# Windowed-pool stage split into column ranges and started earlier, a fourth retention staging buffer, and a split final normalisation at the kernel tail

A Trainium2 kernel in raw Bass for eight cores, reviewed for correctness before it was run.

## The reference

~~~python
import math
import jax, jax.numpy as jnp
from jax import lax
import numpy as np
D_MODEL = 2048
BATCH = 8
SEQ = 2048
DEPTH = 1
MIX_WIDTH = D_MODEL
POOL_WIDTH = D_MODEL // 2
POOL_WINDOWS = (2, 4, 8, 16)
POOL_GROUP = POOL_WIDTH // len(POOL_WINDOWS)
RET_WIDTH = MIX_WIDTH - POOL_WIDTH
RET_HEADS = 4
RET_HEAD_DIM = RET_WIDTH // RET_HEADS
RET_CHUNK = 128
ROPE_BASE = 10000.0
D_FF = -(-8 * D_MODEL // (3 * 256)) * 256
IN_WIDTH = POOL_WIDTH + 4 * RET_WIDTH
N_MOD = 6
EPS = 1e-6
kernel_name = 'hybrid_pool_retention_encoder_block'
def rmsnorm(x, g):
    xf = x.astype(jnp.float32)
    y = xf * lax.rsqrt(jnp.mean(xf * xf, axis=-1, keepdims=True) + EPS)
    return (y * g.astype(jnp.float32)).astype(x.dtype)
def rotary(t):
    S, dh = t.shape[2], t.shape[3]
    half = dh // 2
    inv = 1.0 / (ROPE_BASE ** jnp.linspace(0.0, 1.0, half, dtype=jnp.float32))
    ang = jnp.arange(S, dtype=jnp.float32)[:, None] * inv[None, :]
    cos, sin = jnp.cos(ang), jnp.sin(ang)
    t1, t2 = t[..., :half], t[..., half:]
    return jnp.concatenate([t1 * cos - t2 * sin, t1 * sin + t2 * cos], axis=-1)
def multi_scale_pool(u):
    S = u.shape[1]
    t = jnp.arange(S)
    outs = []
    for gi, w in enumerate(POOL_WINDOWS):
        ug = u[..., gi * POOL_GROUP:(gi + 1) * POOL_GROUP].astype(jnp.float32)
        cs = jnp.concatenate([jnp.zeros_like(ug[:, :1]), jnp.cumsum(ug, axis=1)], axis=1)
        lo = jnp.clip(t - w // 2, 0, S)
        hi = jnp.clip(t + w // 2, 0, S)
        total = cs[:, hi] - cs[:, lo]
        count = (hi - lo).astype(jnp.float32)[None, :, None]
        outs.append(total / count - ug)
    return jnp.concatenate(outs, axis=-1)
def retention_one_direction(q, k, v, log_gamma, include_diag):
    B, H, S, dh = q.shape
    C = RET_CHUNK
    n = S // C
    qc = q.reshape(B, H, n, C, dh)
    kc = k.reshape(B, H, n, C, dh)
    vc = v.reshape(B, H, n, C, dh)
    i = jnp.arange(C)
    diff = (i[:, None] - i[None, :]).astype(jnp.float32)
    mask = diff >= 0 if include_diag else diff > 0
    lg = log_gamma[:, None, None]
    dmat = jnp.where(mask, jnp.exp(jnp.where(mask, diff, 0.0) * lg), 0.0)
    scores = jnp.einsum('bhnid,bhnjd->bhnij', qc, kc) * dmat[None, :, None]
    inner = jnp.einsum('bhnij,bhnjd->bhnid', scores, vc)
    k_decay = jnp.exp((C - 1 - i).astype(jnp.float32)[None, :] * log_gamma[:, None])
    q_decay = jnp.exp((i + 1).astype(jnp.float32)[None, :] * log_gamma[:, None])
    chunk_decay = jnp.exp(C * log_gamma)
    def step(state, qkv):
        q_, k_, v_ = qkv
        cross = jnp.einsum('bhid,bhde->bhie', q_, state) * q_decay[None, :, :, None]
        state = state * chunk_decay[None, :, None, None] + jnp.einsum(
            'bhjd,bhje->bhde', k_ * k_decay[None, :, :, None], v_)
        return state, cross
    xs = (jnp.moveaxis(qc, 2, 0), jnp.moveaxis(kc, 2, 0), jnp.moveaxis(vc, 2, 0))
    state0 = jnp.zeros((B, H, dh, dh), jnp.float32)
    _, cross = lax.scan(step, state0, xs)
    cross = jnp.moveaxis(cross, 0, 2)
    return (inner + cross).reshape(B, H, S, dh)
def setup_inputs(seed: int = 0) -> dict:
    key = jax.random.key(seed)
    ks = jax.random.split(key, 20)
    f32 = jnp.float32
    L = DEPTH
    def nrm(k, shape, fan_in):
        return jax.random.normal(k, shape, f32) * (fan_in ** -0.5)
    base = np.log(-np.log(1.0 - 2.0 ** (-5.0 - np.arange(RET_HEADS)))).astype(np.float32)
    return {
        'x': jax.random.normal(ks[0], (BATCH, SEQ, D_MODEL), f32),
        'c': jax.random.normal(ks[1], (BATCH, D_MODEL), f32),
        'w_ada': nrm(ks[2], (L, D_MODEL, N_MOD * D_MODEL), D_MODEL),
        'b_ada': 0.02 * jax.random.normal(ks[3], (L, N_MOD * D_MODEL), f32),
        'norm1_g': 1.0 + 0.02 * jax.random.normal(ks[4], (L, D_MODEL), f32),
        'w_in': nrm(ks[5], (L, D_MODEL, IN_WIDTH), D_MODEL),
        'pool_w': nrm(ks[6], (L, len(POOL_WINDOWS), POOL_GROUP, POOL_GROUP), POOL_GROUP),
        'pool_scale': 1.0 + 0.02 * jax.random.normal(ks[7], (L, POOL_WIDTH), f32),
        'ret_decay_fwd': jnp.asarray(base)[None, :] + 0.05 * jax.random.normal(ks[8], (L, RET_HEADS), f32),
        'ret_decay_bwd': jnp.asarray(base)[None, :] + 0.05 * jax.random.normal(ks[9], (L, RET_HEADS), f32),
        'w_out': nrm(ks[10], (L, MIX_WIDTH, D_MODEL), MIX_WIDTH),
        'norm2_g': 1.0 + 0.02 * jax.random.normal(ks[11], (L, D_MODEL), f32),
        'w_gate': nrm(ks[12], (L, D_MODEL, D_FF), D_MODEL),
        'w_up': nrm(ks[13], (L, D_MODEL, D_FF), D_MODEL),
        'w_down': nrm(ks[14], (L, D_FF, D_MODEL), D_FF),
        'final_g': 1.0 + 0.02 * jax.random.normal(ks[15], (D_MODEL,), f32),
    }
def reference(x, c, w_ada, b_ada, norm1_g, w_in, pool_w, pool_scale, ret_decay_fwd,
              ret_decay_bwd, w_out, norm2_g, w_gate, w_up, w_down, final_g):
    B, S, D = x.shape
    H, dh = RET_HEADS, RET_HEAD_DIM
    c_act = jax.nn.silu(c)
    def to_heads(t):
        return t.reshape(B, S, H, dh).transpose(0, 2, 1, 3).astype(jnp.float32)
    for l in range(DEPTH):
        mod = (c_act @ w_ada[l] + b_ada[l])[:, None, :]
        sh1, sc1, g1, sh2, sc2, g2 = jnp.split(mod, N_MOD, axis=-1)
        h = rmsnorm(x, norm1_g[l]) * (1.0 + sc1) + sh1
        proj = h @ w_in[l]
        o = POOL_WIDTH
        u_pool = proj[..., :o]
        q = proj[..., o:o + RET_WIDTH]
        k = proj[..., o + RET_WIDTH:o + 2 * RET_WIDTH]
        v = proj[..., o + 2 * RET_WIDTH:o + 3 * RET_WIDTH]
        g = proj[..., o + 3 * RET_WIDTH:]
        pooled = multi_scale_pool(u_pool).reshape(B, S, len(POOL_WINDOWS), POOL_GROUP)
        pool_out = jnp.einsum('bsgc,gcd->bsgd', pooled, pool_w[l].astype(jnp.float32))
        pool_out = (pool_out.reshape(B, S, POOL_WIDTH) * pool_scale[l]).astype(x.dtype)
        qh = rotary(to_heads(q)) * (dh ** -0.5)
        kh = rotary(to_heads(k))
        vh = to_heads(v)
        lg_f = -jnp.exp(ret_decay_fwd[l].astype(jnp.float32))
        lg_b = -jnp.exp(ret_decay_bwd[l].astype(jnp.float32))
        ret_f = retention_one_direction(qh, kh, vh, lg_f, True)
        ret_b = jnp.flip(retention_one_direction(
            jnp.flip(qh, 2), jnp.flip(kh, 2), jnp.flip(vh, 2), lg_b, False), 2)
        ret = ret_f + ret_b
        ret = ret * lax.rsqrt(jnp.mean(ret * ret, axis=-1, keepdims=True) + EPS)
        ret = ret.transpose(0, 2, 1, 3).reshape(B, S, RET_WIDTH).astype(x.dtype)
        ret_out = jax.nn.silu(g) * ret
        mixed = jnp.concatenate([pool_out, ret_out], axis=-1) @ w_out[l]
        x = x + g1 * mixed
        h2 = rmsnorm(x, norm2_g[l]) * (1.0 + sc2) + sh2
        ffn = (jax.nn.silu(h2 @ w_gate[l]) * (h2 @ w_up[l])) @ w_down[l]
        x = x + g2 * ffn
    return rmsnorm(x, final_g)
~~~

## The kernel before

This version passed the check below.

Parts that the change does not touch are left out, as marked.

~~~python
import numpy as np
import concourse.bass as bass
import concourse.mybir as mybir
from concourse.bass_utils import run_bass_kernel_spmd
F32 = mybir.dt.float32
BF16 = mybir.dt.bfloat16
U8 = mybir.dt.uint8
ALU = mybir.AluOpType
AF = mybir.ActivationFunctionType
S = 2048
D = 2048
KC = 16
DFF = 5632
NFC = 44
INW = 5120
CH = 128
NCH = 16
NH = 4
DH = 256
EPS = 1e-6
NCORES = 8
class Buf:
# ... lines 23 to 37 left out
class DSem:
    def __init__(self, nc, name):
        self.h = nc.alloc_semaphore(name)
        self.val = 0
class Sched:
    ENG = ("pe", "act", "dve", "pool", "sp")
    def __init__(self, nc):
        self.nc = nc
        self.sem = {e: nc.alloc_semaphore("eng_" + e) for e in self.ENG}
# ... lines 47 to 54 left out
    def _deps(self, e, reads, writes):
        need = {}
        def add(tok):
            if tok is None:
                return
# ... lines 60 to 111 left out
    def barrier(self, skip=(), skip_dsems=()):
        toks = [(self.sem[e], self.cnt[e]) for e in self.ENG if self.cnt[e] > 0]
        toks += [(d.h, d.val) for d in self.dsems if d.val > 0 and d not in skip_dsems]
        for e in self.ENG:
# ... lines 116 to 118 left out
            for s, v in toks:
# ... lines 120 to 124 left out
                self.seen[e][k] = v
                waits.append((s, v))
            def emit(eng, waits=waits):
                for ws, wv in waits:
# ... lines 129 to 153 left out
class Arena:
    def __init__(self, nc, nbytes):
        self.t = nc.alloc_sbuf_tensor("arena", [128, nbytes], U8)
        self.n = nbytes
        self.off = 0
    def take(self, n):
        o = self.off
        self.off += (n + 63) // 64 * 64
        assert self.off <= self.n, f"SBUF arena overflow {self.off}>{self.n}"
        return o
    def at(self, off, shape, dtype, parts=128):
        esz = 2 if dtype == BF16 else 4
        ne = int(np.prod(shape))
# ... lines 167 to 172 left out
        return ap
    def alloc(self, shape, dtype, parts=128):
        esz = 2 if dtype == BF16 else 4
        return self.at(self.take(int(np.prod(shape)) * esz), shape, dtype, parts)
LN16 = -2.772588722239781
def build_nc():
    nc = bass.Bass("TRN2", target_bir_lowering=False)
    Buf.ranged = []
    def din(name, shape, dt=F32):
        return nc.dram_tensor(name, shape, dt, kind="ExternalInput").ap()
# ... lines 183 to 202 left out
    out = nc.dram_tensor("out", [S, D], F32, kind="ExternalOutput").ap()
    catT = nc.dram_tensor("catT", [8, 128, KC - 2, 256], BF16).ap()
    sc = Sched(nc)
    ar = Arena(nc, 207 * 1024)
    PS = [nc.alloc_psum_tensor(f"ps{i}", [128, 512], F32) for i in range(8)]
    PB = [Buf(f"psb{i}") for i in range(8)]
    NDS = 6
    NWS = 0
    wsc = nc.dram_tensor("wsc", [NWS + 4 * NDS, 128, 4096], BF16).ap()
    x1d = nc.dram_tensor("x1d", [S, D], F32).ap()
    h2d = nc.dram_tensor("h2d", [NCH, 128, KC * 128], BF16).ap()
    actd = nc.dram_tensor("actd", [4, 128, NFC * 512], BF16).ap()
# ... lines 215 to 219 left out
    def precast_down(i):
        db, jg = i // NDS, i % NDS
        sid = NWS + i
        nj = min(8, NFC - jg * 8)
        sc.dma("pool", d_pred, wsc[sid][:, 0:nj * 512], w_down[db][:, jg * 4096:jg * 4096 + nj * 512], writes=[B_wsc[sid]])
    ident = ar.alloc((128,), BF16)
    tmpf = ar.alloc((128,), F32)
    epsb = ar.alloc((1,), F32)
    onef = ar.alloc((1,), F32)
    a1 = ar.alloc((KC,), F32)
    a2 = ar.alloc((KC,), F32)
    g1n_sb = ar.alloc((KC,), F32)
    g2n_sb = ar.alloc((KC,), F32)
    psc_sb = ar.alloc((8,), F32)
    cT_sb = ar.alloc((KC,), F32)
    cact = ar.alloc((KC,), BF16)
    bT = ar.alloc((6, KC), F32)
    modT = ar.alloc((6, KC), F32)
    macc = ar.alloc((2, 2), F32)
    stat = ar.alloc((64,), F32)
    ssq = ar.alloc((16,), F32)
    kd = ar.alloc((8,), F32)
    cdec = ar.alloc((8,), F32)
    dec_sb = ar.alloc((8,), F32)
    lg = ar.alloc((8,), F32)
    edge_sb = ar.alloc((4, 2, 8), F32)
    etmp = ar.alloc((16,), F32)
    mrow0 = ar.alloc((256,), F32, parts=1)
    B_ident, B_gn, B_psc, B_cT, B_bT = Buf("ident"), Buf("gn"), Buf("psc"), Buf("cT"), Buf("bT")
    B_small, B_cact, B_dec, B_T = Buf("small"), Buf("cact"), Buf("dec"), Buf("tables")
    B_modT = [Buf(f"modT{v}") for v in range(6)]
    B_stats = [Buf(f"stat{i}") for i in range(16)]
    statc = [0]
    o_W = [ar.take(8192) for _ in range(3)]
    o_X = ar.take(16384)
    o_hT = ar.take(65536)
    o_KV0 = ar.take(16384)
    o_CS = ar.take(8192)
    o_RT = ar.take(6144)
    o_TAB = ar.take(6144)
    o_MISC = ar.take(3 * 1024 + 4096 + 2048 + 512 + 2048 + 1024 + 2048)
    o_KV1 = ar.take(16384)
    o_SG = ar.take(8192)
    o_SB = ar.take(16384)
    o_QT = ar.take(8192)
    peak = ar.off
    def slot(name, off):
# ... lines 267 to 272 left out
            flat, B_, d_ = self.slots[self.n % len(self.slots)]
            self.n += 1
            sc.dma("pool", d_, flat[:, 0:n], src_ap, reads=reads, writes=[B_])
            return flat, B_
    sW = [slot(f"w{i}", o_W[i]) for i in range(3)]
    sA = [slot(f"a{i}", o_X + i * 8192) for i in range(2)]
    def v3(b):
        return lambda ap: ap.rearrange("p (a b) -> p a b", b=b)
    v256, v512 = v3(256), v3(512)
    sc.dma("sp", sc.dsem("dcT"), cT_sb, cT, writes=[B_cT])
    sc.dma("sp", sc.dsem("dident"), tmpf, identf, writes=[B_ident])
    sc.op("act", lambda e: e.activation(out=cact, in_=cT_sb, func=AF.Silu), reads=[B_cT], writes=[B_cact])
    sc.op("dve", lambda e: e.memset(epsb, EPS), writes=[B_small])
    sc.op("dve", lambda e: e.memset(onef, 1.0), writes=[B_small])
    sc.op("dve", lambda e: e.tensor_copy(out=ident, in_=tmpf), reads=[B_ident], writes=[B_small])
    mrows = [(mrow0, Buf("mrow0"))]
    mctr = [0]
    def mod_slab(ring, v, cb, bank, loaded=None, then=None):
        slab, bs = ring.load(w_ada[v * 8 + cb]) if loaded is None else loaded.pop(0)
        slab = v256(slab)
        rowb, Br = mrows[mctr[0] % len(mrows)]
        mctr[0] += 1
        pb = PB[bank]
        def fn(e):
            ins = None
            for kc in range(KC):
                ins = e.matmul(PS[bank][0:1, 0:256], lhsT=cact[:, kc:kc + 1], rhs=slab[:, kc, :],
                               start=(kc == 0), stop=(kc == KC - 1))
            return ins
        sc.op("pe", fn, reads=[bs, B_cact], writes=[pb])
        sc.op("act", lambda e: e.activation(out=rowb, in_=PS[bank][0:1, 0:256], func=AF.Copy), writes=[pb, Br])
        if then is not None:
            then()
        yield
        def fn2(e):
            ins = None
            for i in range(2):
                ins = e.matmul(PS[bank][:, i:i + 1], lhsT=rowb[0:1, i * 128:(i + 1) * 128], rhs=onef[0:1, 0:1],
                               start=True, stop=True)
            return ins
        sc.op("pe", fn2, reads=[Br, B_small], writes=[pb])
        sc.op("dve", lambda e: e.tensor_tensor(out=modT[:, v, 2 * cb:2 * cb + 2], in0=PS[bank][:, 0:2],
                                              in1=bT[:, v, 2 * cb:2 * cb + 2], op=ALU.add),
              reads=[B_bT], writes=[pb, B_modT[v]])
    c_bc = ar.at(o_X + 12288, (D,), BF16)
# ... lines 318 to 336 left out
    def bcast_row(v, dst, dst_buf, banks):
        for q_ in range(4):
# ... lines 339 to 347 left out
            sc.op("act", lambda e, q_=q_, bank=bank: e.activation(out=dst[:, q_ * 512:(q_ + 1) * 512], in_=PS[bank][:, :], func=AF.Copy),
                  writes=[PB[bank], dst_buf])
    def stat_slot():
        s_ = statc[0] % 16
        statc[0] += 1
# ... lines 353 to 361 left out
    NXT = 4
# ... lines 363 to 366 left out
    L = S + 16
    LB = (L * 4 + 63) // 64 * 64
# ... lines 369 to 375 left out
    PT = [PS[4][:, :].bitcast(BF16), PS[5][:, :].bitcast(BF16)]
# ... lines 377 to 423 left out
    B_ab1 = Buf("ab1")
    sc.op("dve", lambda e: e.scalar_tensor_tensor(out=a1, in0=modT[:, 1, :], scalar=1.0, in1=g1n_sb, op0=ALU.add, op1=ALU.mult),
          reads=[B_modT[1], B_gn], writes=[B_ab1])
    del mrows[1:]
    def scale_tile(t):
        for kc in range(KC):
            t_ = hT[t][:, kc, :]
            rd = [B_ab1] + (B_hTa if kc < 8 else B_hTb)[t * 4:t * 4 + 4]
            if kc % 3 == 2:
                sc.op("act", lambda e, t_=t_, kc=kc: e.activation(out=t_, in_=t_, func=AF.Copy, scale=a1[:, kc:kc + 1]), reads=rd, writes=[B_ht[t][kc]])
            else:
                sc.op("dve", lambda e, t_=t_, kc=kc: e.tensor_scalar(out=t_, in0=t_, scalar1=a1[:, kc:kc + 1], scalar2=None, op0=ALU.mult),
                      reads=rd, writes=[B_ht[t][kc]])
    def shift_tile(t):
        for kc in range(KC):
            t_ = hT[t][:, kc, :]
            if kc % 3 == 2:
                sc.op("act", lambda e, t_=t_, kc=kc: e.activation(out=t_, in_=t_, func=AF.Identity, bias=b1[:, kc:kc + 1]), reads=[B_modT[0]], writes=[B_ht[t][kc]])
            else:
                sc.op("dve", lambda e, t_=t_, kc=kc: e.tensor_scalar(out=t_, in0=t_, scalar1=b1[:, kc:kc + 1], scalar2=None, op0=ALU.add),
                      reads=[B_modT[0]], writes=[B_ht[t][kc]])
    kvT, B_k, B_v = [], [], []
    for s_, o_ in enumerate((o_KV0, o_KV1)):
        kvT.append((ar.at(o_, (2, S), BF16), ar.at(o_ + 8192, (NCH, DH), BF16)))
        B_k.append(Buf(f"k{s_}", o_, 8192))
        B_v.append(Buf(f"v{s_}", o_ + 8192, 8192))
    B_kt = [[Buf(f"k{s_}t{t}") for t in range(4)] for s_ in range(2)]
    B_vn = [[Buf(f"v{s_}n{n}") for n in range(NCH)] for s_ in range(2)]
    csb = [ar.at(o_CS + i * 4096, (2, 512), F32) for i in range(2)]
    B_cs = [Buf(f"cs{i}", o_CS + i * 4096, 4096) for i in range(2)]
    d_cs = [sc.dsem(f"dcs{i}") for i in range(2)]
    rt = [ar.at(o_RT + i * 2048, (512,), F32) for i in range(3)]
    B_rt = [Buf(f"rt{i}", o_RT + i * 2048, 2048) for i in range(3)]
    DmT = ar.at(o_TAB, (4, 128), F32)
    rowfb = ar.at(o_TAB + 2048, (4, 2, 128), F32)
    B_tabm = Buf("tabm", o_TAB, 6144)
    upad = [ar.at(o_, (L,), F32) for o_ in o_up]
    B_up = [Buf(f"up{i}", o_up[i], LB) for i in range(4)]
    sa, B_sa = ar.at(o_sa, (L,), F32), Buf("sa", o_sa, LB)
    sb, B_sb = ar.at(o_sb, (L,), F32), Buf("sb", o_sb, LB)
    pooledT = ar.at(o_po, (2, S), BF16)
    B_pooled = [Buf(f"pooled{f_}", o_po + f_ * 4096, 4096) for f_ in range(2)]
    NSTG = 2
    stg = [ar.at(o_stg + i * 2048, (2, 2, 256), BF16) for i in range(NSTG)]
    B_stg = [Buf(f"stg{i}", o_stg + i * 2048, 2048) for i in range(NSTG)]
    d_stg = [sc.dsem(f"dstg{i}") for i in range(NSTG)]
    pw = [ar.at(o_pw + i * 1024, (2, 256), BF16) for i in range(2)]
    B_pw = [Buf(f"pw{i}", o_pw + i * 1024, 1024) for i in range(2)]
    d_pw = [sc.dsem(f"dpw{i}") for i in range(2)]
    B_edge, B_etmp = Buf("edge"), Buf("etmp")
    qT = ar.at(o_QT, (2, S), BF16)
    sgT = ar.at(o_SG, (2, S), BF16)
    Sb_all = ar.at(o_SB, (NCH, 512), BF16)
    o3 = [o_MISC]
    def mview(shape, dt, name):
        esz = 2 if dt == BF16 else 4
        n = int(np.prod(shape)) * esz
        o_ = o3[0]
        o3[0] += n
        return ar.at(o_, shape, dt), Buf(name, o_, n)
    def mviews(k, shape, dt, name):
        r_ = [mview(shape, dt, name + str(i)) for i in range(k)]
        return [a_ for a_, _ in r_], [b_ for _, b_ in r_]
    Sf, B_Sf = mviews(2, (512,), BF16, "Sf")
    S32, B_S32 = mviews(2, (512,), F32, "S32")
    kdt2, B_kdt = mviews(2, (2, DH), BF16, "kdt")
    PTm, B_PTm = mviews(2, (128,), BF16, "PTm")
    qfb, B_qfb = mviews(2, (2, 2, 128), BF16, "qfb")
    retn, B_retn = mviews(2, (DH,), BF16, "retn")
    rstg, B_rstg = mviews(3, (2, 256), BF16, "rstg")
    assert o3[0] <= o_KV1
    d_rstg = [sc.dsem(f"drstg{n}") for n in range(3)]
    B_qR = Buf("qR", o_QT, 8192)
    B_sgR = Buf("sgR", o_SG, 8192)
    B_SbR = Buf("SbR", o_SB, 16384)
    B_qT = [Buf(f"qT{t}") for t in range(4)]
    B_sg = [Buf(f"sg{t}") for t in range(4)]
    B_Sb = [Buf(f"Sb{n}") for n in range(NCH)]
    PTb = {b_: PS[b_][:, :].bitcast(BF16) for b_ in (3, 7)}
    cm = ar.at(o_CS, (514,), F32)
    B_cm = Buf("cm", o_CS, 2112)
    B_kd = Buf("kd")
    ttmps = [rt[i][:, 0:128] for i in range(2)]
    ttc = [0]
    def small_loads():
        sc.dma("sp", sc.dsem("dedge"), edge_sb.rearrange("p a b c -> p (a b c)"), edge, writes=[B_edge])
        sc.dma("sp", sc.dsem("ddec"), dec_sb, decay, writes=[B_dec])
        sc.dma("sp", d_misc[2], g2n_sb, g2n, writes=[B_gn])
        sc.dma("sp", d_misc[3], psc_sb, pscale, writes=[B_psc])
        sc.dma("sp", sc.dsem("dcm"), cm, cmat, writes=[B_cm])
    def tables():
        sc.op("act", lambda e: e.activation(out=lg, in_=dec_sb, func=AF.Exp), reads=[B_dec], writes=[B_T])
        sc.op("dve", lambda e: e.tensor_scalar(out=lg, in0=lg, scalar1=-1.0, scalar2=None, op0=ALU.mult), writes=[B_T])
        sc.op("act", lambda e: e.activation(out=cdec, in_=lg, func=AF.Exp, scale=128.0), writes=[B_T])
        Am, Bm, rF, rB = cm[:, 0:128], cm[:, 128:256], cm[:, 256:384], cm[:, 384:512]
        cF, cB = cm[:, 512:513], cm[:, 513:514]
        def tmp():
            i = ttc[0] % 2
            ttc[0] += 1
            return ttmps[i], B_rt[i]
        for h in range(NH):
            lf = lg[:, h:h + 1]
            lb = lg[:, 4 + h:5 + h]
            tt_, Bt = tmp()
            sc.op("dve", lambda e, lf=lf, tt_=tt_: e.tensor_scalar(out=tt_, in0=Am, scalar1=lf, scalar2=LN16, op0=ALU.mult, op1=ALU.add),
                  reads=[B_cm, B_T], writes=[Bt])
            sc.op("dve", lambda e, lb=lb, tt_=tt_: e.scalar_tensor_tensor(out=tt_, in0=Bm, scalar=lb, in1=tt_, op0=ALU.mult, op1=ALU.add),
                  reads=[B_cm, B_T], writes=[Bt])
            sc.op("act", lambda e, h=h, tt_=tt_: e.activation(out=DmT[:, h, :], in_=tt_, func=AF.Exp), reads=[Bt], writes=[B_tabm])
            yield
            for w_, (row, l_) in enumerate(((rF, lf), (rB, lb))):
                tt_, Bt = tmp()
                sc.op("dve", lambda e, row=row, l_=l_, tt_=tt_: e.tensor_scalar(out=tt_, in0=row, scalar1=l_, scalar2=LN16, op0=ALU.mult, op1=ALU.add),
                      reads=[B_cm, B_T], writes=[Bt])
                sc.op("act", lambda e, h=h, w_=w_, tt_=tt_: e.activation(out=rowfb[:, h, w_, :], in_=tt_, func=AF.Exp), reads=[Bt], writes=[B_tabm])
                yield
            for w_, (col, l_) in enumerate(((cF, lf), (cB, lb))):
                tt_, Bt = tmp()
                sc.op("dve", lambda e, col=col, l_=l_, tt_=tt_: e.tensor_tensor(out=tt_[:, 0:1], in0=col, in1=l_, op=ALU.mult), reads=[B_cm, B_T], writes=[Bt])
                sc.op("act", lambda e, h=h, w_=w_, tt_=tt_: e.activation(out=kd[:, 4 * w_ + h:4 * w_ + h + 1], in_=tt_[:, 0:1], func=AF.Exp), reads=[Bt], writes=[B_kd])
                yield
    rdT = [B_T, B_kd, B_tabm]
    win_order = [("p", 3), ("p", 2), ("p", 1), ("p", 0)]
# ... lines 547 to 560 left out
    def prefetch_in(upto):
        while win_n[0] < min(upto, len(win_order)):
# ... lines 563 to 565 left out
            win_n[0] += 1
    def load_pw(gi):
        sc.dma("pool", d_pw[gi % 2], pw[gi % 2], pool_w[gi].rearrange("(cc p) d -> p cc d", p=128), writes=[B_pw[gi % 2]])
    abank = [0]
    upc = [0]
    stgc = [0]
    def inproj_group(slab, bs, fc, tt):
        bank = abank[0] % 3
        abank[0] += 1
        def fn(e):
            ins = None
            for kc in range(KC):
                ins = e.matmul(PS[bank][:, :], lhsT=slab[:, kc, fc * 128:(fc + 1) * 128], rhs=hT[tt][:, kc, :],
                               start=(kc == 0), stop=(kc == KC - 1))
            return ins
        sc.op("pe", fn, reads=[bs] + B_ht[tt], writes=[PB[bank]])
        return bank
    def pool_unit(gi, fc):
        return (3 - gi) % 2 * 2 + fc
    def pool_group(gi, fc, tt):
        slab, bs = slabs_in[("p", gi)]
        u = pool_unit(gi, fc)
        up = upad[u]
        if tt == 0:
            sc.op("dve", lambda e, up=up: e.memset(up[:, 0:8], 0.0), writes=[B_up[u]])
            sc.op("dve", lambda e, up=up: e.memset(up[:, 8 + S:16 + S], 0.0), writes=[B_up[u]])
        bank = inproj_group(slab, bs, fc, tt)
        sc.op("act", lambda e: e.activation(out=up[:, 8 + tt * 512:8 + (tt + 1) * 512], in_=PS[bank][:, :], func=AF.Copy),
              writes=[PB[bank], B_up[u]])
    def pool_win(gi, fc):
        u = pool_unit(gi, fc)
        up, Bu = upad[u], B_up[u]
        if True:
            sc.op("dve", lambda e, up=up: e.tensor_tensor(out=sa[:, 1:L], in0=up[:, 0:L - 1], in1=up[:, 1:L], op=ALU.add),
                  reads=[Bu], writes=[B_sa])
            cur, curB, oth, othB, lo = sa, B_sa, sb, B_sb, 1
            for sh in (1, 2, 4)[:gi]:
                if sh != 2:
                    yield
                nlo = lo + sh
                hi = L - nlo
                sc.op("dve", lambda e, cur=cur, oth=oth, nlo=nlo, hi=hi, sh=sh: e.tensor_tensor(
                    out=oth[:, nlo:hi], in0=cur[:, nlo - sh:hi - sh], in1=cur[:, nlo + sh:hi + sh], op=ALU.add), reads=[curB], writes=[othB])
                cur, curB, oth, othB, lo = oth, othB, cur, curB, nlo
            w = 2 << gi
            po, Bp = pooledT[:, fc, :], B_pooled[fc]
            sc.op("dve", lambda e, cur=cur, up=up, po=po, w=w: e.scalar_tensor_tensor(
                out=po, in0=cur[:, 8:8 + S], scalar=1.0 / w, in1=up[:, 8:8 + S], op0=ALU.mult, op1=ALU.subtract), reads=[curB, Bu], writes=[Bp])
            for sd, c0 in ((0, 8), (1, S)):
                sc.op("dve", lambda e, cur=cur, sd=sd, c0=c0: e.tensor_tensor(
                    out=etmp[:, sd * 8:sd * 8 + 8], in0=cur[:, c0:c0 + 8], in1=edge_sb[:, gi, sd, :], op=ALU.mult), reads=[curB, B_edge], writes=[B_etmp])
                sc.op("dve", lambda e, up=up, po=po, sd=sd, c0=c0: e.tensor_tensor(
                    out=po[:, c0 - 8:c0], in0=etmp[:, sd * 8:sd * 8 + 8], in1=up[:, c0:c0 + 8], op=ALU.subtract), reads=[B_etmp, Bu], writes=[Bp])
            yield
    def pool_lin(gi):
        for tt in range(4):
            si = stgc[0] % NSTG
            stgc[0] += 1
            for dc in range(2):
                bank = 4 + (2 * stgc[0] + dc) % 4
                def fn(e, bank=bank, dc=dc, tt=tt):
                    ins = None
                    for cc in range(2):
                        ins = e.matmul(PS[bank][:, :], lhsT=pw[gi % 2][:, cc, dc * 128:(dc + 1) * 128],
                                       rhs=pooledT[:, cc, tt * 512:(tt + 1) * 512], start=(cc == 0), stop=(cc == 1))
                    return ins
                sc.op("pe", fn, reads=[B_pw[gi % 2]] + B_pooled, writes=[PB[bank]])
                col = gi * 2 + dc
                sc.op("act", lambda e, bank=bank, si=si, col=col, dc=dc: e.activation(
                    out=stg[si][:, :, dc, :], in_=PS[bank][:, :].rearrange("p (a b) -> p a b", b=256),
                    func=AF.Copy, scale=psc_sb[:, col:col + 1]), reads=[B_psc], writes=[PB[bank], B_stg[si]])
            for th in range(2):
                sc.dma("sp", d_stg[si], catT[2 * tt + th][:, gi * 2:gi * 2 + 2, :], stg[si][:, th], reads=[B_stg[si]], writes=[B_cat[2 * tt + th]])
            yield
    csc = [0]
    def cs_load():
        i = csc[0]
        csc[0] += 1
        if i < 8 * NH:
            sc.dma("sp", d_cs[i % 2], csb[i % 2].rearrange("p a b -> p (a b)"), cs[i % 4], writes=[B_cs[i % 2]])
    ropec = [0]
    def rope_steps(key, dstT, dstR, dstB):
        slab, bs = slabs_in[key]
        for tt in range(4):
# ... lines 650 to 654 left out
            p0 = PS[b0][:, :]
            sc.op("dve", lambda e, p0=p0, co=co: e.tensor_tensor(out=rt[0], in0=p0, in1=co, op=ALU.mult), reads=[B_cs[i]], writes=[PB[b0], B_rt[0]])
            sc.op("dve", lambda e, p0=p0, si=si: e.tensor_tensor(out=rt[1], in0=p0, in1=si, op=ALU.mult), reads=[B_cs[i]], writes=[PB[b0], B_rt[1]])
            yield
# ... lines 659 to 759 left out
    def outs(h):
# ... lines 761 to 778 left out
        def outmm(n):
# ... lines 780 to 782 left out
            if n > 0:
                terms += [(qfb[p][:, 0, dc, :], Sf[n % 2][:, dc * 256:(dc + 1) * 256]) for dc in range(2)]
                rd.append(B_Sf[n % 2])
            if n < NCH - 1:
                terms += [(qfb[p][:, 1, dc, :], Sb_all[:, n, dc * 256:(dc + 1) * 256]) for dc in range(2)]
                rd += [B_Sb[n], B_SbR]
            def fo(e):
                ins = None
                for i, (l_, r_) in enumerate(terms):
                    ins = e.matmul(PS[5][:, 0:256], lhsT=l_, rhs=r_, start=(i == 0), stop=(i == len(terms) - 1))
                return ins
            sc.op("pe", fo, reads=rd, writes=[PB[5]])
            ss, sd, rs, Bs = stat_slot()
            sc.op("act", lambda e: e.activation(out=retn[p], in_=PS[5][:, 0:256], func=AF.Square, accum_out=ss),
                  writes=[B_retn[p], Bs, PB[5]])
            sc.op("act", lambda e: e.activation(out=sd, in_=ss, func=AF.Sqrt, scale=1.0 / DH, bias=epsb), reads=[B_small], writes=[Bs])
            def late():
                sc.op("dve", lambda e: e.reciprocal(out=rs, in_=sd), writes=[Bs])
                sc.op("act", lambda e: e.activation(out=retn[p], in_=PS[5][:, 0:256], func=AF.Copy, scale=rs),
                      reads=[Bs], writes=[PB[5], B_retn[p]])
            deferred.append(late)
        def outtr(n):
            p = n % 2
            ns = slice(n * 128, (n + 1) * 128)
            def ftr(e):
                ins = None
                for ec in range(2):
                    ins = e.transpose(out=PTb[3][:, ec * 128:(ec + 1) * 128], in_=retn[p][:, ec * 128:(ec + 1) * 128], identity=ident)
                return ins
            sc.op("pe", ftr, reads=[B_retn[p], B_small], writes=[PB[3]])
            if h == NH - 1:
                dst, wr = qT[:, :, ns], [B_qo[n]]
            else:
                r4 = (n // 2) % 3
                hs = slice((n % 2) * 128, (n % 2) * 128 + 128)
                dst, wr = rstg[r4][:, :, hs], [B_rstg[r4]]
            sc.op("dve", lambda e: e.tensor_tensor(out=dst, in0=PTb[3][:, 0:256].rearrange("p (a b) -> p a b", b=128),
                                                  in1=sgT[:, :, ns], op=ALU.mult),
                  reads=[B_sg[n // 4], B_sgR], writes=[PB[3]] + wr)
            if h < NH - 1 and n % 2 == 1:
                sc.dma("sp", d_rstg[r4], catT[n // 2][:, 8 + 2 * h:10 + 2 * h, :], rstg[r4], reads=[B_rstg[r4]], writes=[B_cat[n // 2]])
        for r in range(NCH + 2):
            if r < NCH - 1:
                k_delta(h, r, "f", r == 0, 6)
            if r % 2 == 0 and r + 2 < NCH - 1:
                k_tr(h, (r + 2, r + 3) if r + 3 < NCH - 1 else (r + 2,), "f")
            if r < NCH:
                scores(r)
            if 0 <= r - 1 < NCH:
                outmm(r - 1)
            if 0 <= r - 2:
                outtr(r - 2)
            yield
    B_qo = [Buf(f"qo{n}") for n in range(NCH)]
    def alternate(ga, gb, lead=0, on_first=None):
        for _ in range(lead):
            next(ga)
            yield
        live = [gb, ga] if lead else [ga, gb]
        while live:
            for g in list(live):
                for _ in range(2):
                    try:
                        next(g)
                    except StopIteration:
                        live.remove(g)
                        if on_first is not None and len(live) == 1:
                            on_first()
                        break
# ... lines 852 to 883 left out
    def run_producer(gen, cons, rate):
        acc = 0.0
        it = iter(gen)
        while True:
# ... lines 888 to 896 left out
            while acc >= 1.0:
                acc -= 1.0
                next(cons, None)
    def drain(g):
        for _ in g:
            flush()
    def chain_gens(*gs):
        for g in gs:
            for _ in g:
                yield
    prefetch_in(2)
    load_pw(3)
# ... lines 909 to 912 left out
    def norm_ahead(m):
        next(p1[m])
        if m + 4 < NCH:
            xload(m + 4)
    scale_tile(0)
    pool_group(3, 0, 0)
    pool_group(3, 1, 0)
    norm_ahead(4)
    pool_group(2, 0, 0)
    norm_ahead(5)
    next(p1[4], None)
    pool_group(2, 1, 0)
    for m in (5, 6, 7):
        norm_ahead(m + 1)
        next(p1[m], None)
    for t in range(1, 4):
        scale_tile(t)
        for q_, (gi, fc) in enumerate(units_a):
            m = (t + 1) * 4 + q_
            if m + 1 < NCH:
                norm_ahead(m + 1)
            if m < NCH:
                next(p1[m], None)
            pool_group(gi, fc, t)
            if t == 3 and q_ == 0:
                drain(pool_win(3, 0))
        if t == 2:
            small_loads()
            for _ in range(4):
                ada_load()
            prefetch_in(3)
    tabs = tables()
    prefetch_in(4)
    for _ in range(7):
        mod_step()
    def stream_a():
        yield from pool_win(3, 1)
        yield from pool_lin(3)
        load_pw(1)
        yield from pool_win(2, 0)
        yield from pool_win(2, 1)
        yield from pool_lin(2)
        load_pw(0)
    sa_ = stream_a()
    units_b = [(1, 0), (1, 1), (0, 0), (0, 1)]
    c_in = ar.at(o_KV0 + 8192, (D,), F32)
    B_cin = Buf("cin", o_KV0 + 8192, 8192)
    for q_, (gi, fc) in enumerate(units_b):
        for tt in range(4):
            flush()
            if (tt % 2 == 0 or q_ == 0) and mstate[0] < 8:
                mod_step()
            if (q_, tt) == (0, 3):
                sc.dma("sp", sc.dsem("dcin"), c_in, crow.partition_broadcast(128), writes=[B_cin])
            pool_group(gi, fc, tt)
            next(sa_, None)
            if tt % 2 == 0:
                next(sa_, None)
            next(tabs, None)
            next(tabs, None)
            if (q_, tt) == (2, 2):
                drain(tabs)
                cs_load()
                cs_load()
        if q_ == 1:
            prefetch_in(6)
    pos = 4
    drain(sa_)
    def stream_b():
        for gi in (1, 0):
            yield from pool_win(gi, 0)
            yield from pool_win(gi, 1)
            yield from pool_lin(gi)
    while mstate[0] < 8:
# ... lines 987 to 1013 left out
    NXR = 3
# ... lines 1015 to 1047 left out
    obk = [0]
    def wout_group(m, db):
        xi = m % NXR
        ci = (m // 2) % 2
# ... lines 1052 to 1173 left out
    NAS = 6
# ... lines 1175 to 1217 left out
    NJP = NFC // 2
# ... lines 1219 to 1233 left out
    for q_, (jp, tt) in enumerate(seq4):
# ... lines 1235 to 1250 left out
        if q_ % 4 == 3:
# ... lines 1252 to 1256 left out
            if jq == 1:
                sc.dma("sp", d_fg, fg_bc, fgr.partition_broadcast(128), writes=[B_fg])
    assert nextdown[0] == 4 * NDS
    for b_ in B_wsc[NWS:]:
        b_.w = (d_pred.h, d_pred.val)
    o_xo = [o_x1, o_x1 + 8192, o_x1 + 16384, o_KV0]
    xo = [ar.at(o_, (D,), F32) for o_ in o_xo]
    B_xo = [Buf(f"xo{m}", o_xo[m], 8192) for m in range(4)]
    d_xo = [sc.dsem(f"dxo{m}") for m in range(4)]
    d_o = [sc.dsem(f"dout{m}") for m in range(4)]
    B_ssq = [Buf(f"ssq{m}") for m in range(4)]
    junk5 = ar.at(o_X + 12288, (512,), BF16)
    d_last = [sc.dsem(f"dlast{g_}") for g_ in range(NDS)]
    def load_xo(tt):
        for m in range(4):
            r0 = (tt * 4 + m) * 128
            sc.dma("sp", d_xo[m], xo[m], x1d[r0:r0 + 128, :], reads=[B_x1d[tt * 4 + m]], writes=[B_xo[m]])
    def finish_db(tt, db, m, bank):
        ds_ = slice(db * 512, (db + 1) * 512)
        ti = tctr[0] % 2
        tctr[0] += 1
        sc.op("dve", lambda e: e.tensor_tensor(out=tmpA[ti], in0=PS[bank][:, :], in1=g2_bc[:, ds_], op=ALU.mult),
              reads=[B_g2], writes=[PB[bank], B_tmpA[ti]])
        sc.op("dve", lambda e: e.tensor_tensor(out=xo[m][:, ds_], in0=xo[m][:, ds_], in1=tmpA[ti], op=ALU.add),
              reads=[B_tmpA[ti]], writes=[B_xo[m]])
        sc.op("act", lambda e: e.activation(out=junk5, in_=xo[m][:, ds_], func=AF.Square, accum_out=ssq[:, m * 4 + db:m * 4 + db + 1]),
              reads=[B_xo[m]], writes=[B_junk, B_ssq[m]])
    def finish_m(tt, m):
        ss, sd, rs, Bs = stat_slot()
        sc.op("dve", lambda e: e.reduce_sum(out=ss, in_=ssq[:, m * 4:m * 4 + 4], axis=mybir.AxisListType.X), reads=[B_ssq[m]], writes=[Bs])
        sc.op("act", lambda e: e.activation(out=sd, in_=ss, func=AF.Sqrt, scale=1.0 / D, bias=epsb), reads=[B_small], writes=[Bs])
        sc.op("dve", lambda e: e.reciprocal(out=rs, in_=sd), writes=[Bs])
        sc.op("dve", lambda e: e.scalar_tensor_tensor(out=xo[m], in0=xo[m], scalar=rs, in1=fg_bc, op0=ALU.mult, op1=ALU.mult),
              reads=[Bs, B_fg], writes=[B_xo[m]])
        r0 = (tt * 4 + m) * 128
        sc.dma("sp", d_o[m], out[r0:r0 + 128, :], xo[m], reads=[B_xo[m]])
    load_xo(0)
    for tt in range(4):
        s_ = tt % 2
        if tt < 3:
            for g_ in range(NDS):
                load_chunk(tt + 1, g_)
        for db in range(4):
            bo = 4 - 4 * (db % 2)
            dsl = []
            last = tt == 3 and db == 3
            for jg in range(NDS):
                nj = min(8, NFC - jg * 8)
                sid = NWS + db * NDS + jg
                if last:
                    slab, sB = chunk[0][jg], B_ch[0][jg]
                    sc.dma("pool", d_last[jg], slab[:, 0:nj * 512], wsc[sid][:, 0:nj * 512], reads=[B_wsc[sid]], writes=[sB])
# ... lines 1309 to 1311 left out
                chv, chB = v512(chunk[s_][jg]), B_ch[s_][jg]
                dsl.append((slab, sB, nj, chv, chB))
                if last:
                    continue
                def fn(e, slab=slab, jg=jg, nj=nj, bo=bo, chv=chv):
                    ins = None
# ... lines 1318 to 1321 left out
                                           start=(j == 0), stop=(j == NFC - 1))
                    return ins
                sc.op("pe", fn, reads=[sB, chB], writes=PB[bo:bo + 4])
            if last:
                for m in range(4):
                    for jg, (slab, sB, nj, chv, chB) in enumerate(dsl):
                        def fn(e, slab=slab, jg=jg, nj=nj, m=m, bo=bo, chv=chv):
                            ins = None
                            for a in range(nj):
                                j = jg * 8 + a
                                ins = e.matmul(PS[bo + m][:, :], lhsT=chv[:, a, m * 128:(m + 1) * 128], rhs=slab[:, a, :],
                                               start=(j == 0), stop=(j == NFC - 1))
                            return ins
                        sc.op("pe", fn, reads=[sB, chB], writes=[PB[bo + m]])
                    finish_db(tt, db, m, bo + m)
                    finish_m(tt, m)
            else:
                for m in range(4):
                    finish_db(tt, db, m, bo + m)
        if tt < 3:
            for m in range(4):
                finish_m(tt, m)
            load_xo(tt + 1)
    sc.barrier()
    sc.replay()
    print("arena peak", peak, "ops", sc.cnt, "sems", len(sc.dsems) + 5)
    return nc
def _consts():
    half = 128
    inv = (1.0 / (np.float32(10000.0) ** np.linspace(0.0, 1.0, half, dtype=np.float32))).astype(np.float32)
    ang = (np.arange(S, dtype=np.float32)[:, None] * inv[None, :]).astype(np.float32)
    cs = np.stack([np.cos(ang).T, np.sin(ang).T], axis=1).astype(np.float32)
    cs = np.ascontiguousarray(cs.reshape(128, 2, 4, 512).transpose(2, 0, 1, 3)).reshape(4, 128, 1024)
    j = np.arange(128)[:, None]
    i = np.arange(128)[None, :]
# ... lines 1357 to 1364 left out
    edge = np.zeros((128, 4, 2, 8), np.float32)
    for gi, w in enumerate((2, 4, 8, 16)):
        lo = np.clip(t - w // 2, 0, S)
        hi = np.clip(t + w // 2, 0, S)
        ic = 1.0 / (hi - lo).astype(np.float32)
        edge[:, gi, 0, :] = ic[None, 0:8]
        edge[:, gi, 1, :] = ic[None, S - 8:S]
    return cs, cm, edge.reshape(128, 64), np.eye(128, dtype=np.float32)
_NC_CACHE = {}
# ... lines 1374 to 1408 left out
~~~

## The change

The change starts the widest pooling window before its projection has finished. Dependency tracking for each padded row buffer is split into four column ranges, and `pool_win` takes a column range and yields after each DVE step so that its work interleaves more finely with the projections. The idle `mrow0` bytes become a fourth `rstg` slot, so retention output stores can run further ahead. At the tail, the last row tile is pre-multiplied by the final gain and its normalisation is divided between ACT and DVE, with two half-row stores.

~~~diff
--- before.py
+++ after.py
@@ -243,9 +243,10 @@
     dec_sb = ar.alloc((8,), F32)
     lg = ar.alloc((8,), F32)
     edge_sb = ar.alloc((4, 2, 8), F32)
     etmp = ar.alloc((16,), F32)
-    mrow0 = ar.alloc((256,), F32, parts=1)
+    o_mrow = ar.take(1024)
+    mrow0 = ar.at(o_mrow, (256,), F32, parts=1)
     B_ident, B_gn, B_psc, B_cT, B_bT = Buf("ident"), Buf("gn"), Buf("psc"), Buf("cT"), Buf("bT")
     B_small, B_cact, B_dec, B_T = Buf("small"), Buf("cact"), Buf("dec"), Buf("tables")
     B_modT = [Buf(f"modT{v}") for v in range(6)]
     B_stats = [Buf(f"stat{i}") for i in range(16)]
@@ -284,9 +285,9 @@
     sc.op("act", lambda e: e.activation(out=cact, in_=cT_sb, func=AF.Silu), reads=[B_cT], writes=[B_cact])
     sc.op("dve", lambda e: e.memset(epsb, EPS), writes=[B_small])
     sc.op("dve", lambda e: e.memset(onef, 1.0), writes=[B_small])
     sc.op("dve", lambda e: e.tensor_copy(out=ident, in_=tmpf), reads=[B_ident], writes=[B_small])
-    mrows = [(mrow0, Buf("mrow0"))]
+    mrows = [(mrow0, Buf("mrow0", o_mrow, 1024))]
     mctr = [0]
     def mod_slab(ring, v, cb, bank, loaded=None, then=None):
         slab, bs = ring.load(w_ada[v * 8 + cb]) if loaded is None else loaded.pop(0)
         slab = v256(slab)
@@ -457,9 +458,10 @@
     DmT = ar.at(o_TAB, (4, 128), F32)
     rowfb = ar.at(o_TAB + 2048, (4, 2, 128), F32)
     B_tabm = Buf("tabm", o_TAB, 6144)
     upad = [ar.at(o_, (L,), F32) for o_ in o_up]
-    B_up = [Buf(f"up{i}", o_up[i], LB) for i in range(4)]
+    up_cut = [0] + [8 + t * 512 for t in range(1, 4)] + [L]
+    B_up = [[Buf(f"up{i}_{t}", o_up[i] + up_cut[t] * 4, (up_cut[t + 1] - up_cut[t]) * 4) for t in range(4)] for i in range(4)]
     sa, B_sa = ar.at(o_sa, (L,), F32), Buf("sa", o_sa, LB)
     sb, B_sb = ar.at(o_sb, (L,), F32), Buf("sb", o_sb, LB)
     pooledT = ar.at(o_po, (2, S), BF16)
     B_pooled = [Buf(f"pooled{f_}", o_po + f_ * 4096, 4096) for f_ in range(2)]
@@ -490,10 +492,12 @@
     PTm, B_PTm = mviews(2, (128,), BF16, "PTm")
     qfb, B_qfb = mviews(2, (2, 2, 128), BF16, "qfb")
     retn, B_retn = mviews(2, (DH,), BF16, "retn")
     rstg, B_rstg = mviews(3, (2, 256), BF16, "rstg")
+    rstg.append(ar.at(o_mrow, (2, 256), BF16))
+    B_rstg.append(Buf("rstg3", o_mrow, 1024))
     assert o3[0] <= o_KV1
-    d_rstg = [sc.dsem(f"drstg{n}") for n in range(3)]
+    d_rstg = [sc.dsem(f"drstg{n}") for n in range(4)]
     B_qR = Buf("qR", o_QT, 8192)
     B_sgR = Buf("sgR", o_SG, 8192)
     B_SbR = Buf("SbR", o_SB, 16384)
     B_qT = [Buf(f"qT{t}") for t in range(4)]
@@ -506,11 +510,12 @@
     ttmps = [rt[i][:, 0:128] for i in range(2)]
     ttc = [0]
     def small_loads():
         sc.dma("sp", sc.dsem("dedge"), edge_sb.rearrange("p a b c -> p (a b c)"), edge, writes=[B_edge])
-        sc.dma("sp", sc.dsem("ddec"), dec_sb, decay, writes=[B_dec])
         sc.dma("sp", d_misc[2], g2n_sb, g2n, writes=[B_gn])
         sc.dma("sp", d_misc[3], psc_sb, pscale, writes=[B_psc])
+    def table_loads():
+        sc.dma("sp", sc.dsem("ddec"), dec_sb, decay, writes=[B_dec])
         sc.dma("sp", sc.dsem("dcm"), cm, cmat, writes=[B_cm])
     def tables():
         sc.op("act", lambda e: e.activation(out=lg, in_=dec_sb, func=AF.Exp), reads=[B_dec], writes=[B_T])
         sc.op("dve", lambda e: e.tensor_scalar(out=lg, in0=lg, scalar1=-1.0, scalar2=None, op0=ALU.mult), writes=[B_T])
@@ -586,38 +591,45 @@
         slab, bs = slabs_in[("p", gi)]
         u = pool_unit(gi, fc)
         up = upad[u]
         if tt == 0:
-            sc.op("dve", lambda e, up=up: e.memset(up[:, 0:8], 0.0), writes=[B_up[u]])
-            sc.op("dve", lambda e, up=up: e.memset(up[:, 8 + S:16 + S], 0.0), writes=[B_up[u]])
+            sc.op("dve", lambda e, up=up: e.memset(up[:, 0:8], 0.0), writes=[B_up[u][0]])
+            sc.op("dve", lambda e, up=up: e.memset(up[:, 8 + S:16 + S], 0.0), writes=[B_up[u][3]])
         bank = inproj_group(slab, bs, fc, tt)
         sc.op("act", lambda e: e.activation(out=up[:, 8 + tt * 512:8 + (tt + 1) * 512], in_=PS[bank][:, :], func=AF.Copy),
-              writes=[PB[bank], B_up[u]])
-    def pool_win(gi, fc):
+              writes=[PB[bank], B_up[u][tt]])
+    def pool_win(gi, fc, a=8, b=8 + S):
         u = pool_unit(gi, fc)
-        up, Bu = upad[u], B_up[u]
-        if True:
-            sc.op("dve", lambda e, up=up: e.tensor_tensor(out=sa[:, 1:L], in0=up[:, 0:L - 1], in1=up[:, 1:L], op=ALU.add),
-                  reads=[Bu], writes=[B_sa])
-            cur, curB, oth, othB, lo = sa, B_sa, sb, B_sb, 1
-            for sh in (1, 2, 4)[:gi]:
-                if sh != 2:
-                    yield
-                nlo = lo + sh
-                hi = L - nlo
-                sc.op("dve", lambda e, cur=cur, oth=oth, nlo=nlo, hi=hi, sh=sh: e.tensor_tensor(
-                    out=oth[:, nlo:hi], in0=cur[:, nlo - sh:hi - sh], in1=cur[:, nlo + sh:hi + sh], op=ALU.add), reads=[curB], writes=[othB])
-                cur, curB, oth, othB, lo = oth, othB, cur, curB, nlo
-            w = 2 << gi
-            po, Bp = pooledT[:, fc, :], B_pooled[fc]
-            sc.op("dve", lambda e, cur=cur, up=up, po=po, w=w: e.scalar_tensor_tensor(
-                out=po, in0=cur[:, 8:8 + S], scalar=1.0 / w, in1=up[:, 8:8 + S], op0=ALU.mult, op1=ALU.subtract), reads=[curB, Bu], writes=[Bp])
-            for sd, c0 in ((0, 8), (1, S)):
-                sc.op("dve", lambda e, cur=cur, sd=sd, c0=c0: e.tensor_tensor(
-                    out=etmp[:, sd * 8:sd * 8 + 8], in0=cur[:, c0:c0 + 8], in1=edge_sb[:, gi, sd, :], op=ALU.mult), reads=[curB, B_edge], writes=[B_etmp])
-                sc.op("dve", lambda e, up=up, po=po, sd=sd, c0=c0: e.tensor_tensor(
-                    out=po[:, c0 - 8:c0], in0=etmp[:, sd * 8:sd * 8 + 8], in1=up[:, c0:c0 + 8], op=ALU.subtract), reads=[B_etmp, Bu], writes=[Bp])
+        up = upad[u]
+        shs = (1, 2, 4)[:gi]
+        rngs = [(a, b)]
+        for sh in reversed(shs):
+            rngs.insert(0, (rngs[0][0] - sh, rngs[0][1] + sh))
+        l0, h0 = rngs[0]
+        Bu = [B_up[u][t] for t in range(4) if up_cut[t] < h0 and up_cut[t + 1] > l0 - 1]
+        sc.op("dve", lambda e: e.tensor_tensor(out=sa[:, l0:h0], in0=up[:, l0 - 1:h0 - 1], in1=up[:, l0:h0], op=ALU.add),
+              reads=Bu, writes=[B_sa])
+        cur, curB, oth, othB = sa, B_sa, sb, B_sb
+        for i, sh in enumerate(shs):
             yield
+            nlo, hi = rngs[i + 1]
+            sc.op("dve", lambda e, cur=cur, oth=oth, nlo=nlo, hi=hi, sh=sh: e.tensor_tensor(
+                out=oth[:, nlo:hi], in0=cur[:, nlo - sh:hi - sh], in1=cur[:, nlo + sh:hi + sh], op=ALU.add), reads=[curB], writes=[othB])
+            cur, curB, oth, othB = oth, othB, cur, curB
+        yield
+        w = 2 << gi
+        po, Bp = pooledT[:, fc, :], B_pooled[fc]
+        sc.op("dve", lambda e, cur=cur: e.scalar_tensor_tensor(
+            out=po[:, a - 8:b - 8], in0=cur[:, a:b], scalar=1.0 / w, in1=up[:, a:b], op0=ALU.mult, op1=ALU.subtract), reads=[curB] + Bu, writes=[Bp])
+        for sd, c0 in ((0, 8), (1, S)):
+            if not a <= c0 < b:
+                continue
+            sc.op("dve", lambda e, cur=cur, sd=sd, c0=c0: e.tensor_tensor(
+                out=etmp[:, sd * 8:sd * 8 + 8], in0=cur[:, c0:c0 + 8], in1=edge_sb[:, gi, sd, :], op=ALU.mult), reads=[curB, B_edge], writes=[B_etmp])
+            sc.op("dve", lambda e, sd=sd, c0=c0: e.tensor_tensor(
+                out=po[:, c0 - 8:c0], in0=etmp[:, sd * 8:sd * 8 + 8], in1=up[:, c0:c0 + 8], op=ALU.subtract), reads=[B_etmp] + Bu, writes=[Bp])
+        yield
+    CUT = 8 + 1016
     def pool_lin(gi):
         for tt in range(4):
             si = stgc[0] % NSTG
             stgc[0] += 1
@@ -812,9 +824,9 @@
             sc.op("pe", ftr, reads=[B_retn[p], B_small], writes=[PB[3]])
             if h == NH - 1:
                 dst, wr = qT[:, :, ns], [B_qo[n]]
             else:
-                r4 = (n // 2) % 3
+                r4 = (n // 2) % 4
                 hs = slice((n % 2) * 128, (n % 2) * 128 + 128)
                 dst, wr = rstg[r4][:, :, hs], [B_rstg[r4]]
             sc.op("dve", lambda e: e.tensor_tensor(out=dst, in0=PTb[3][:, 0:256].rearrange("p (a b) -> p a b", b=128),
                                                   in1=sgT[:, :, ns], op=ALU.mult),
@@ -924,8 +936,10 @@
     pool_group(2, 1, 0)
     for m in (5, 6, 7):
         norm_ahead(m + 1)
         next(p1[m], None)
+    small_loads()
+    early = chain_gens(pool_win(3, 0, 8, CUT), pool_win(3, 1, 8, CUT))
     for t in range(1, 4):
         scale_tile(t)
         for q_, (gi, fc) in enumerate(units_a):
             m = (t + 1) * 4 + q_
@@ -933,21 +947,25 @@
                 norm_ahead(m + 1)
             if m < NCH:
                 next(p1[m], None)
             pool_group(gi, fc, t)
+            if t == 2:
+                for _ in range(3):
+                    next(early, None)
             if t == 3 and q_ == 0:
-                drain(pool_win(3, 0))
+                drain(early)
+                drain(pool_win(3, 0, CUT, 8 + S))
         if t == 2:
-            small_loads()
+            table_loads()
             for _ in range(4):
                 ada_load()
             prefetch_in(3)
     tabs = tables()
     prefetch_in(4)
     for _ in range(7):
         mod_step()
     def stream_a():
-        yield from pool_win(3, 1)
+        yield from pool_win(3, 1, CUT, 8 + S)
         yield from pool_lin(3)
         load_pw(1)
         yield from pool_win(2, 0)
         yield from pool_win(2, 1)
@@ -1289,8 +1307,26 @@
         sc.op("dve", lambda e: e.scalar_tensor_tensor(out=xo[m], in0=xo[m], scalar=rs, in1=fg_bc, op0=ALU.mult, op1=ALU.mult),
               reads=[Bs, B_fg], writes=[B_xo[m]])
         r0 = (tt * 4 + m) * 128
         sc.dma("sp", d_o[m], out[r0:r0 + 128, :], xo[m], reads=[B_xo[m]])
+    B_xh5 = [[Buf(f"xoh{m}_{i}", o_xo[m] + i * 4096, 4096) for i in range(2)] for m in range(4)]
+    d_oh = [[sc.dsem(f"douth{m}_{i}") for i in range(2)] for m in range(4)]
+    def ahead_m(m):
+        sc.op("dve", lambda e: e.tensor_tensor(out=xo[m][:, 0:1536], in0=xo[m][:, 0:1536], in1=fg_bc[:, 0:1536], op=ALU.mult),
+              reads=[B_fg], writes=[B_xo[m]])
+    def finish_split(tt, m):
+        ss, sd, rs, Bs = stat_slot()
+        sc.op("dve", lambda e: e.reduce_sum(out=ss, in_=ssq[:, m * 4:m * 4 + 4], axis=mybir.AxisListType.X), reads=[B_ssq[m]], writes=[Bs])
+        sc.op("act", lambda e: e.activation(out=sd, in_=ss, func=AF.Sqrt, scale=1.0 / D, bias=epsb), reads=[B_small], writes=[Bs])
+        sc.op("dve", lambda e: e.reciprocal(out=rs, in_=sd), writes=[Bs])
+        sc.op("act", lambda e: e.activation(out=xo[m][:, 0:1024], in_=xo[m][:, 0:1024], func=AF.Copy, scale=rs), reads=[B_xo[m], Bs], writes=[B_xh5[m][0]])
+        sc.op("dve", lambda e: e.scalar_tensor_tensor(out=xo[m][:, 1536:], in0=xo[m][:, 1536:], scalar=rs, in1=fg_bc[:, 1536:], op0=ALU.mult, op1=ALU.mult),
+              reads=[Bs, B_fg], writes=[B_xh5[m][1]])
+        sc.op("dve", lambda e: e.tensor_scalar(out=xo[m][:, 1024:1536], in0=xo[m][:, 1024:1536], scalar1=rs, scalar2=None, op0=ALU.mult),
+              reads=[Bs], writes=[B_xh5[m][1]])
+        r0 = (tt * 4 + m) * 128
+        for i in range(2):
+            sc.dma("sp", d_oh[m][i], out[r0:r0 + 128, i * 1024:i * 1024 + 1024], xo[m][:, i * 1024:i * 1024 + 1024], reads=[B_xh5[m][i]])
     load_xo(0)
     for tt in range(4):
         s_ = tt % 2
         if tt < 3:
@@ -1333,12 +1369,14 @@
                                                start=(j == 0), stop=(j == NFC - 1))
                             return ins
                         sc.op("pe", fn, reads=[sB, chB], writes=[PB[bo + m]])
                     finish_db(tt, db, m, bo + m)
-                    finish_m(tt, m)
+                    finish_split(tt, m)
             else:
                 for m in range(4):
                     finish_db(tt, db, m, bo + m)
+                    if tt == 3 and db == 2:
+                        ahead_m(m)
         if tt < 3:
             for m in range(4):
                 finish_m(tt, m)
             load_xo(tt + 1)
~~~

## The check

The check is the build for the chip, then a run in the instruction-level simulator with its race detector on. The run must end, and the outputs must be finite and agree with the reference within bounds. The ways it can end:

A. it passes
B. a data race: two accesses to the same memory (SBUF, PSUM or DRAM) that nothing orders, a PSUM bank conflict among them
C. a semaphore race: a wait that different increments can meet, or an increment or clear that is not ordered with a wait and can change what the wait sees
D. deadlock or hang: instructions wait on each other for ever, whether the build finds the cycle, the simulator stops, or the run times out
E. NaN or inf turns up in an output or on the way
F. wrong values: finite, but they differ from the reference by more than the check allows
G. a read of memory that was never written or still holds another tile's data, or an access out of bounds
H. the build refuses the kernel: no space, an operand or instruction that the hardware rules do not allow, or a check of the builder such as low-precision accumulation
I. the chip stops the program with an error

## The review, before the run

**Column ranges of `upad`.** `up_cut` is 0, 520, 1032, 1544, 2064. The ACT copy for `tt` writes `8+tt*512` to `8+(tt+1)*512`, and the pads fall in ranges 0 and 3, so every write matches its Buf.

**Early half of `pool_win`, `gi=3`.** With `b=CUT=1024` the ranges are (1,1031), (2,1030), (4,1028), (8,1024). The reads touch `up[0:1031]`, which lies inside tt 0 and 1, both emitted before `t == 2`. The second half reads 1016 to 2062, and `Bu` selects ranges 1, 2 and 3. Each edge correction runs in exactly one half, and `edge_sb` is now loaded before the early half.

**`sa`, `sb`, `pooledT`.** `early` is drained before `pool_win(3, 0, CUT, 8 + S)`, so no two windows interleave on the shared scratch. Its placement against the x tiles is in omitted lines. The region sizes fit a layout with no overlap, and keeping `cm` late in `table_loads` agrees with that.

**`rstg[3]` over `mrow0`.** Both are 1024 bytes and both Bufs carry the range. `mod_step` finishes eight slabs before the heads (`while mstate[0] < 8`). Nothing visible uses `mrow0` later.

**Tail.** `ahead_m` runs after the third Square of each row tile and writes `B_xo[m]`, so it waits for ACT. The last `finish_db` touches only columns 1536 and up. Columns 0:1536 receive fg then rs, and 1536: receives both in one operation. Each half store reads its own Buf, and `B_xh5` overlaps `B_xo` by range. The nine added semaphores look affordable.

**Yield counts against reuse of `upad`: the least trusted place.** `pool_unit` maps `gi=2, fc=0` and `gi=0, fc=0` to the same unit 2. Their order depends only on how many times `sa_` has been advanced.

The unchanged `units_b` loop advances it `next(sa_, None)` once per `tt`, and twice when `tt % 2 == 0`. That is 6 per unit, so 12 before `q_ == 2`.

- Old yields: `pool_win(3,1)` took 3 and `pool_lin(3)` took 4. `pool_win(2,0)` used nexts 8 and 9, and `pool_win(2,1)` used 10 and 11. All were emitted within 12.
- New yields: `pool_win` yields before every shift, again before the `scalar_tensor_tensor`, and again at the end. `pool_win(3, 1, CUT, 8 + S)` uses nexts 1 to 5 and `pool_lin(3)` uses 6 to 9.
- `pool_win(2,0)` then emits its first add at next 10, shift 1 at 11 and shift 2 at 12. The final operation, `in1=up[:, a:b]`, comes at next 13.

At `q_ == 2, tt == 0`, `pool_group(0, 0, 0)` runs before next 13. It copies the projection of group 0 into `up[:, 8:520]` of unit 2. Next 13 then subtracts group 0's values from group 2's window sums for tokens 0 to 511, and the left edge correction reads the same overwritten columns.

The Buf tokens do not prevent this. The ACT write waits for the DVE adds already emitted, and the later DVE read waits for the ACT write. Everything is ordered and finite, so the race detector has nothing to report.

The other reuses hold. Unit 1 is overwritten after 6 nexts and its last read is at next 5. Unit 3 is overwritten after 18, and `pool_win(2,1)` finishes at 17.

**Size of the error.** Half the input channels of one pool group are wrong over a quarter of the tokens. The subtracted value is an unrelated projection of order one. Through `pool_w`, `w_out` and `g1` this is roughly 0.2 on outputs of order one in those rows, far above bf16 noise.

Chances: A 7%, B 4%, C 1%, D 1%, E 1%, F 83%, G 1%, H 2%, I 0%.

Forecast: F

## The result

The version gave wrong values.

~~~text
output 0 (8, 2048, 2048): relative error 1.144e-01 (under 2e-2 is asked for); farthest at (6, 412, 1585): 0.8094097375869751 for -2.041614294052124
~~~

## The repair

A later version passed the same check. Against the failing version:

~~~diff
--- before.py
+++ after.py
@@ -978,20 +978,19 @@
     for q_, (gi, fc) in enumerate(units_b):
         for tt in range(4):
             flush()
             if (tt % 2 == 0 or q_ == 0) and mstate[0] < 8:
                 mod_step()
             if (q_, tt) == (0, 3):
                 sc.dma("sp", sc.dsem("dcin"), c_in, crow.partition_broadcast(128), writes=[B_cin])
             pool_group(gi, fc, tt)
             next(sa_, None)
-            if tt % 2 == 0:
-                next(sa_, None)
+            next(sa_, None)
             next(tabs, None)
             next(tabs, None)
             if (q_, tt) == (2, 2):
                 drain(tabs)
                 cs_load()
                 cs_load()
         if q_ == 1:
             prefetch_in(6)
     pos = 4
~~~

## Why

**The fault.** `pool_unit` is `(3 - gi) % 2 * 2 + fc`, so group 2 with `fc` 0 and group 0 with `fc` 0 share unit 2 of `upad`. The `units_b` loop refills that unit with `pool_group(0, 0, tt)` while `stream_a` still has to read it for `pool_win(2, 0)`. Only the pace of `next(sa_, None)` keeps the read ahead of the refill.

The change made `pool_win` yield more often and left that pace alone. The unchanged lines are `next(sa_, None)` on each trip and a second one under `if tt % 2 == 0:`. That is 2 + 1 + 2 + 1 = 6 advances per unit, so 12 before `q_ == 2`.

| Piece of `stream_a` | Advances before the change | Advances after it |
|---|---|---|
| `pool_win(3, 1)`, then its second half only | 1–3 | 1–5 |
| `pool_lin(3)` | 4–7 | 6–9 |
| `pool_win(2, 0)` | 8–9 | 10–13 |
| `pool_win(2, 1)` | 10–11 | 14–17 |

After the change, advance 10 emits the first add of `pool_win(2, 0)`. Advances 11 and 12 emit the two shifts. Advance 13 emits the `scalar_tensor_tensor` with `in1=up[:, a:b]` and the edge corrections.

At `q_ == 2`, `tt == 0` the loop calls `pool_group(gi, fc, tt)` first, with 12 advances done. The ACT copy puts group 0's projection into `up[:, 8:520]`. Advance 13 comes next. It subtracts group 0's values from group 2's window sums for tokens 0 to 511. The sums themselves are right, because the adds were emitted earlier.

The new value is finite, and `B_up[u][0]` orders the read after the write. The version therefore reached the value comparison: "relative error 1.144e-01 (under 2e-2 is asked for)". The worst element is at row 412, inside tokens 0 to 511.

**The repair.** Replacing the conditional second advance by an unconditional `next(sa_, None)` gives 8 advances per unit, so 16 before `q_ == 2`. Advance 13 now falls at `q_ == 1`, `tt == 2`, before unit 2 is refilled. The other reuses also hold: unit 1 is last read at advance 5 and refilled after 8, and unit 3 is last read at 17 and refilled after 24.

This removes the wrong order itself, so it is a cure and not a silenced check. The order still depends on counting, though, with three advances to spare for unit 2. Draining `pool_win(2, 0)` explicitly before the first `pool_group(0, 0, 0)` would tie the two together (not run).

The repair has no other lines. The range Bufs of `upad`, the early half window, the fourth `rstg` slot and the split tail are all in the version that passed, so none of them needed a change to pass.

**Not settled.** One position is printed, not a map of errors. That the damage stops at token 511 follows from the code alone. How the relative error is formed is not stated, so its size cannot be matched exactly.

## On a chip

The harm would be the same on a chip: the semaphore waits would enforce the wrong order, and the subtraction would read group 0's projection with no error raised. This rests on the emission order in the kernel's code and on the values the simulator computed; no chip run is shown.

## The review in hindsight

The review named the cause and the letter. The deciding step was to number the advances of `sa_` against the trips of an unchanged loop: "The final operation, `in1=up[:, a:b]`, comes at next 13", set against 12 advances before `q_ == 2`. It paired that with `pool_unit`, which sends both groups to unit 2.

It also said why the race detector would stay silent: a refill emitted before the read is ordered like any other write. The predicted damage, tokens 0 to 511, fits the reported row 412.

Its checks of units 1 and 3 were counted the same way and hold. It left the placement of `early` against the x tiles open, because those lines are left out. The version that passed keeps that code unchanged. No real flaw stands out.

## What to carry to other kernels

When a Python generator emits instructions and another loop advances it, each yield is part of the ordering. After adding or moving a yield, recount which advance emits the last read of every shared buffer, and compare it with the trip that refills the buffer.

Dependency tracking that follows emission order will faithfully order a read behind the wrong write. A race detector can stay silent on such a fault; here the count of advances foretold it and the comparison with the reference showed it.
